# A change to a kernel

A Trainium2 kernel in raw Bass. Each change is traced through the code before it is run; then its result is given, and at the end why.

## The inputs

From the reference program:

~~~python
D_MODEL = 1024
BATCH = 1
SEQ = 256
DEPTH = 1
HEAD_DIM = 128
HEADS_PER_GROUP = 4
DILATED_GROUPS = ((128, 1), (512, 4), (2048, 16))
N_GROUPS = 3
N_ATTN_HEADS = N_GROUPS * HEADS_PER_GROUP
ATTN_QKV_WIDTH = N_ATTN_HEADS * HEAD_DIM
ATTN_OUT_WIDTH = HEADS_PER_GROUP * HEAD_DIM
BAND_BLOCK = 128
LRU_WIDTH = D_MODEL
LRU_HEADS = 4
LRU_HEAD_DIM = LRU_WIDTH // LRU_HEADS
CONV_WIDTH = 4
LRU_C = 8.0
D_FF = 2816
REL_BUCKETS = 32
REL_MAX_DISTANCE = 2048
NORM_EPS = 1e-6
N_BRANCHES = 2
W_IN_COLS = 3 * ATTN_QKV_WIDTH + 2 * LRU_WIDTH + N_BRANCHES * D_MODEL
GRID_W = 64
CTX_LEN = 256
MIX_WIDTH = D_MODEL
RWKV_WIDTH = MIX_WIDTH // 2
HEAD_SIZE = 64
RWKV_HEADS = RWKV_WIDTH // HEAD_SIZE
FNET_WIDTH = MIX_WIDTH - RWKV_WIDTH
FNET_GROUPS = 8
FNET_GROUP_W = FNET_WIDTH // FNET_GROUPS
DECAY_LORA = 64
ICLR_LORA = 64
GATE_LORA = 128
N_DIR = 2
SHIFT_WIDTH = 3 * RWKV_WIDTH + N_DIR * (DECAY_LORA + ICLR_LORA + GATE_LORA)
IN_WIDTH = SHIFT_WIDTH + FNET_WIDTH
TOP_K = 4
def setup_inputs(seed=0):
    out = dict(first_inputs(seed))
    for name, value in second_inputs(seed + 1).items():
        if name != "x":
            out[name + "_2"] = value
    return out
def setup_inputs(seed=0):
    import zlib
    import numpy as np
    out = dict(_drawn_inputs(seed))
    spreads = {}
    factors = {'lru_b_x': 8.0,
     'lru_b_a': 8.0,
     'ffn2_norm_post': 3.153,
     'b_ada_2': 3.713,
     'w2_decay_2': 8.0,
     'a0_2': 3.046,
     'a2_iclr_2': 3.723,
     'r_k_2': 6.254,
     'k_k_2': 3.706,
     'k_a_2': 3.397,
     'gn_g_2': 8.0,
     'gn_b_2': 32.005,
     'b_fno_2': 26.88,
     'b_router_2': 26.603,
     'b1_2': 27.597,
     'b2_2': 8.0,
     'ln2_b_2': 2.806,
     'ln1_b_2': 2.717}
    for name, (base, spread) in spreads.items():
        noise = np.random.default_rng([zlib.crc32(name.encode()), seed]).standard_normal(out[name].shape)
        drawn = base * np.exp(spread * noise) if base else spread * noise
        out[name] = __import__('jax').numpy.asarray(drawn.astype(out[name].dtype))
    for name, factor in factors.items():
        out[name] = (out[name] * factor).astype(out[name].dtype)
    return out
~~~

## The kernel

This version passes the check below. Parts that the changes do not touch are left out, as marked.

~~~python
import math
from contextlib import ExitStack
import concourse.bass as bass
from concourse import mybir
import numpy as np
F32 = mybir.dt.float32
I32 = mybir.dt.int32
U32 = mybir.dt.uint32
ALU = mybir.AluOpType
ACT = mybir.ActivationFunctionType
AX = mybir.AxisListType.X
P = 128
D = 1024
KD = D // P
S = 256
# ... lines 16 to 20 left out
NHD = NG * HG
# ... lines 22 to 24 left out
LH = 8
NEG = -1.0e30
CH = 64
HN = 64
RH = 8
RW = RH * HN
NE = 32
TOPK = 4
BS = 128
# ... lines 34 to 37 left out
RING = 8
SLOT = 3072
# ... lines 40 to 49 left out
N_OUT = N_REC + 3
N_FFN2 = N_OUT + 3
N_ADA = N_FFN2 + 1
ADA = 16
N_IN2 = N_FFN2 + FT + ADA
N_MOE = N_IN2 + 8
def win_slot(i):
    return N_WIN + i + (2 if i >= REC_BEFORE else 0)
def ffn_slot(tag, j):
    return N_FFN1 + j if tag == "f1" else N_FFN2 + j + min(j, ADA)
IN2_TILES = (3, 3, 3, 3, 2, 2, 2, 2)
def expert_blocks():
    singles = [(2 + i,) for i in range(NBIG)]
    pairs = [(r, r + 1) for r in range(2 + NBIG, NE, 2)]
    res, pairs = [], [(0, 1)] + pairs
    for kind in "222122212212221222":
        res.append((singles if kind == "1" else pairs).pop(0))
    assert not singles and not pairs
    return res
BLOCKS = expert_blocks()
NBLK = len(BLOCKS)
CAPACITY = [HALF] * 2 + [BS] * NBIG + [HALF] * (NE - 2 - NBIG)
assert sorted(r for b in BLOCKS for r in b) == list(range(NE))
W1_AT, W2_AT, MTOT = [], [], 0
for _s in range(NBLK + 1):
    if _s < NBLK:
        W1_AT.append(MTOT)
        MTOT += KD * len(BLOCKS[_s])
    if _s:
        W2_AT.append(MTOT)
        MTOT += KD // 2 * len(BLOCKS[_s - 1])
def w1_chunk(s, k, a):
    w = len(BLOCKS[s])
    return W1_AT[s] + 2 * (k // 2 * w + a) + k % 2
def chunk_tables():
    used, landings, landed_in = {}, {}, [0] * MC
    for s in range(NBLK + 1):
        if s < NBLK:
            for k in range(KD):
                for a in range(len(BLOCKS[s])):
                    used[w1_chunk(s, k, a)] = len(used) + 1
        if s:
            for i in range(KD // 2 * len(BLOCKS[s - 1])):
                used[W2_AT[s - 1] + i] = len(used) + 1
    for s in range(NBLK + 1):
        pieces = [W1_AT[s] + i for i in range(0, KD * len(BLOCKS[s]), 2)] if s < NBLK else []
        pieces += [W2_AT[s - 1] + i for i in range(KD // 2 * len(BLOCKS[s - 1]))] if s else []
        for n in pieces:
            landed_in[n % MC] += 1
            landings[n] = landed_in[n % MC]
    return used, landings
USED_AT, LANDINGS = chunk_tables()
def shape_constants():
    f = np.float32
    i = np.arange(P)
    r, c = i[:, None], i[None, :]
    same = (r // CH) == (c // CH)
    cols = {}
    cols["ident"] = np.eye(P)
    ic, jc = (i % CH)[:, None], np.arange(CH)[None, :]
    cols["ident64"] = ic == jc
    for d in (0, 1):
        before = (r < c) if d == 0 else (r > c)
        cols[f"cum_exc{d}"] = -DECAY / 2 * (same & before)
        cols[f"cum_inc{d}"] = -DECAY / 2 * (same & (before | (r == c)))
        cols[f"cum_rem{d}"] = -DECAY / 2 * (same & ~before & (r != c))
        total = [cols[f"cum_{n}{d}"].sum(0)[:, None] for n in ("exc", "inc", "rem")]
        cols[f"base{d}"] = np.concatenate([total[0], total[1], -total[1], total[2]], 1)
        before = (ic < jc) if d == 0 else (ic > jc)
# ... lines 119 to 125 stand in the diff
    k = np.arange(HN)
    ang = 2 * np.pi * np.outer(k, k) / HN
    z = np.zeros((HN, HN))
    blk = lambda m: np.block([[m, z], [z, m]])
    cols["dft_c"] = np.concatenate([blk(np.cos(ang)), blk(np.sin(ang))], 1) / np.sqrt(HN)
    t = np.arange(S)
    ang = 2 * np.pi * ((np.outer(t, t)) % S) / S
    for tt in range(TT):
        cols[f"dft_t{tt}"] = np.cos(ang[tt * P:(tt + 1) * P]) / np.sqrt(S)
        cols[f"dft_s{tt}"] = -np.sin(ang[tt * P:(tt + 1) * P]) / np.sqrt(S)
    cols["earlier"] = r < c
    cols["ones"] = np.ones((P, P))
    cols["slots"] = np.tile(1 + np.arange(3 * BS)[None], (P, 1))
    cols["count"] = np.tile(np.arange(NE)[None], (P, 1))
    e = np.arange(NE)
    key = (NE - 1 - e) + (e < 2) * 65536.0
    cols["key_row"] = np.tile(key[None], (P, 1))
    cols["key_col"] = np.tile(key, 4)[:, None]
    cols["expert"] = np.tile(e, 4)[:, None]
    cols["own"] = (np.arange(P) % NE)[:, None] == np.arange(2)[None]
    cols["room"] = np.tile(BS - np.array(CAPACITY)[None], (P, 1))
    names, at = {}, 0
    for n, a in cols.items():
        names[n] = (at, a.shape[1])
        at += a.shape[1]
    blob = np.concatenate([np.asarray(a, np.float64) for a in cols.values()], 1).astype(f)
    return names, blob
def bias_constants():
    buckets, far = 32, 2048
    dist = 255 - np.arange(EXT)
    half = buckets // 2
    nf = np.maximum(dist, 1).astype(np.float32)
    large = half + (np.log(nf / half) / math.log(far / half) * (buckets - half)).astype(np.int32)
    bucket = np.where(dist < half, dist, np.minimum(large, buckets - 1))
    hot = np.zeros((buckets, NG, EXT), np.float32)
    mask = np.full((1, NG, EXT), NEG, np.float32)
    for g, d in enumerate(DILATION):
        ok = (dist >= 0) & (dist % d == 0) & (dist <= BAND * d)
        hot[bucket[ok], g, np.nonzero(ok)[0]] = 1.0
        mask[0, g, ok] = 0.0
    return hot.reshape(buckets, NG * EXT), mask.reshape(1, NG * EXT)
CONST_AT, CONST_BLOB = shape_constants()
NCONST = CONST_BLOB.shape[1]
BIAS_HOT, BIAS_MASK = bias_constants()
COLUMN_ROWS = [("ffn1_norm_pre", 8), ("mix_norm_pre", 8), ("ffn2_norm_pre", 8), ("conv_w", 32),
               ("conv_b", 8), ("lru_b_x", 8), ("lru_b_a", 8), ("lru_a_param", 8), ("mu_shift_2", 16),
               ("c_2", 8), ("c_ctx_2", 8), ("b_fno_2", 4), ("b_ada_2", 48), ("ln0_g_2", 8), ("ln0_b_2", 8), ("ln1_g_2", 8), ("ln1_b_2", 8)]
ROWS_ACT = 6
COL_AT, _n = {}, 0
for _name, _rows in COLUMN_ROWS:
    if _n // P != (_n + _rows - 1) // P:
        _n = -(-_n // P) * P
    COL_AT[_name] = _n
    _n += _rows
NCOLS = _n
assert NCOLS <= 2 * P
SHARED = {
    "pe_1": (("cols_tp", 2), ("ext_mm", 12), ("qk", 16), ("v", 4), ("att_scores", 8), ("lru", 14), ("rec2", 9),
             ("attb", 6), ("recb", 5), ("ctx_tp", 4), ("gate_tp", 1), ("hT2_tp", 4), ("in2", 12), ("xcs_mm", 8), ("spec_mm", 4), ("fno_mm", 4),
             ("rw_tp1", 1), ("out2_1", 2), ("rw_tp0", 1), ("out2_0", 2), ("h2_tp1", 2), ("fold_mm", 1), ("logits1", 1), ("h2_tp0", 2), ("logits0", 1),
             ("ranks_mm", 1), ("totals_mm", 1), ("ids_mm", 1), ("turned", 1), ("sorted_mm", 1)),
    "act_1": (("sp_exp", 1), ("qk_out0", 12), ("v_out0", 4), ("att_exp", 8), ("gate_out", 10), ("lru_gate", 16),
              ("lru_tanh", 8), ("lru_square", 8), ("lru_sqrt", 1), ("gate_out2", 14), ("cs", 2), ("hT2_ctx", 8), ("hT2_act", 12), ("p_read", 20), ("lora", 2), ("xcs", 8), ("spec", 4),
              ("fno", 4), ("catT", 2), ("h2T1", 8), ("fold_pairs", 1), ("h2T0", 4), ("ek", 2), ("mask4", 1)),
    "dve_1": (("cols", 3), ("ext", 12), ("qk_out1", 12), ("v_out1", 4), ("att_scored", 8), ("decay8", 1),
              ("lru_gx", 8), ("lru_ratio", 8), ("recT", 1), ("att_merged", 8), ("rec_merged", 8),
              ("modT", 2), ("fold", 4), ("gate_rows", 1), ("hT2", 4), ("cmu", 3), ("x0", 2), ("lat_shift", 16), ("gate_lora", 1), ("xhat", 2), ("h2T0d", 4), ("top", 1), ("mask", 1), ("ranked", 1),
              ("sel0", 1), ("perm", 1), ("xs0", 4), ("cnt", 1), ("GT", 1), ("rkT", 1), ("acc0", 2), ("sorted", 1), ("b2g", 1)),
    "dve_2": (("att_max", 8), ("xc", 8), ("log_a", 8), ("gw", 1)),
# ... lines 195 to 209 left out
def build(nc, x, out):
    with ExitStack() as ctx:
# ... lines 212 to 218 left out
        def up(name):
            shared, base = EVENT.get(name, (name, 0))
            counted[name] = counted.get(name, 0) + 1
            if shared != name:
                counted[shared] = counted.get(shared, 0) + 1
                assert counted[shared] == base + counted[name], name
            return sems(name), 1
        def at(name, n):
            return sems(name), n + EVENT.get(name, (name, 0))[1]
        def now(name):
            return at(name, counted[name])
# ... lines 230 to 235 left out
        cols = sb("cols", [P, NCOLS])
        stat = sb("stat", [P, 64])
        arena = sb("arena", [P, AW])
        ps = ctx.enter_context(nc.psum_tensor("ps", [P, 8, 512], F32))
        shear = nc.dram_tensor("shear", [NHD, P, EXT], F32, kind="Internal")
        def k_(name, lo=0, n=None, rows=P):
            pos, w = CONST_AT[name]
            return const[0:rows, pos + lo:pos + lo + (w if n is None else n)]
        ident = k_("ident")
        def col(name, i=0, n=1):
            return cols[:, COL_AT[name] + i:COL_AT[name] + i + n]
# ... lines 247 to 276 left out
        catT, rw, state = area(arena, [[P, 8, S], [P, TT, RW], [P, 2, RH // 2, HN]], 9216)
# ... lines 278 to 285 left out
        HP = RH // 2
        (tok_c, tok_l, sgm, av, kd0, Rt, Kt, Bt, BT, KT, ME, Zs, WU, FTs, dec, y0, y1, bonus, kds) = area(
            ringf, [[P, 6, RW], [P, 8, RW], [P, RW], [P, RW], [P, RW], [P, RW], [P, RW], [P, RW], [P, HP, P], [P, HP, P],
                    [P, 2 * RH, HN], [P, RH, HN], [P, RH, 2 * HN], [P, 2 * HP, HN], [P, 2 * HP, HN], [P, RW], [P, RW], [P, 2, RW], [P, RW]],
            0, RING * SLOT)
        pairs_of = [[P, 2, HP, P], [P, 2, RH, HN], [P, 2, RH, HN], [P, 2, RH, HN], [P, 2, RW], [P, 2, RW]]
        AR, MbT, MkT, TI, AXs, BK = zip(area(ringf, pairs_of, 17408, RING * SLOT), area(arena, pairs_of, 0, 12 * 2 * S))
# ... lines 293 to 354 left out
        def send(e, n):
# ... lines 356 to 360 left out
            for dst, src in loads[n]:
                e.dma_start(dst, src).then_inc(sems(f"w_landed{n % RING}"), 16)
# ... lines 363 to 369 left out
        def root_ahead_act(a):
            a.activation(stat[:, 63:64], k_("ident", 0, 1), ACT.Sqrt)
# ... lines 372 to 398 left out
        def pre_out_dve(d, tag, gain, b):
            tt, k0 = b // 2, 4 * (b % 2)
            d.wait_ge(*at("xn_tp", nth(PRES, tag, 4, b + 1)))
            d.tensor_tensor(uT[:, k0:k0 + 4, tt * P:(tt + 1) * P], ps[:, b, :].rearrange("p (a b) -> p a b", b=P),
                            col(gain, k0, 4).unsqueeze(2).to_broadcast([P, 4, P]), ALU.mult).then_inc(*up("uT"))
# ... lines 404 to 448 left out
        def first_norm_act(a):
# ... lines 450 to 454 left out
            a.wait_ge(*at("cols", 1))
# ... lines 456 to 574 left out
        def setup_pe(pe):
            pe.wait_ge(*at("row0_in", 16))
            pe.wait_ge(*at("const_in", 16))
            pe.transpose(ps[:, 7, 0:8], rows[0:8, 0, :], k_("ident", 0, 8, 8)).then_inc(*up("cols_tp"))
        def setup_end_pe(pe):
            pe.wait_ge(*at("rows_in_a", 16 * (ROWS_ACT - 1)))
            pe.wait_ge(*at("rows_in_p", 16 * (len(COLUMN_ROWS) - ROWS_ACT)))
            pe.transpose(ps[:, 2, 0:ROWS_A], rows[0:ROWS_A, 0, :], k_("ident", 0, ROWS_A, ROWS_A))
            pe.transpose(ps[:, 2, P:P + ROWS_B], rows[0:ROWS_B, 1, :], k_("ident", 0, ROWS_B, ROWS_B)).then_inc(*up("cols_tp"))
        def bias_pe(pe, i):
            if 0 <= i < NHD:
# ... lines 586 to 588 left out
                elif i == 0:
                    pe.wait_ge(*at("cols", 3))
                pe.matmul(ps[:, 2 + i % 2, 0:EXT], table_sb[:, i:i + 1].to_broadcast([32, P]),
                                      hot[:, (i // HG) * EXT:(i // HG + 1) * EXT], start=True, stop=True).then_inc(*up("ext_mm"))
        def setup_dve(d):
            d.wait_ge(*at("cols_tp", 1))
            d.tensor_copy(cols[:, 0:8], ps[:, 7, 0:8]).then_inc(*up("cols"))
            d.wait_ge(*now("cols"))
        def setup_end_dve(d):
            d.wait_ge(*at("cols_tp", 2))
            d.tensor_copy(cols[:, P:NCOLS], ps[:, 2, P:NCOLS]).then_inc(*up("cols"))
            d.tensor_copy(cols[:, 8:ROWS_A], ps[:, 2, 8:ROWS_A]).then_inc(*up("cols"))
            d.wait_ge(*now("cols"))
# ... lines 602 to 635 left out
        def qkv_out(e, copy, parity):
            e.wait_ge(*at("ext_out", 16 * NHD))
            for t in QK:
                if t[1] % 2 == parity:
                    tile_done(e, "qk", t)
                    dst = qT if t[1] < NHD else kT
                    copy(dst[:, t[1] % NHD, :], ps[:, t[1] % 4, 0:S]).then_inc(*up(f"qk_out{parity}"))
# ... lines 643 to 828 left out
            d.tensor_scalar_add(y, z, 2.0).then_inc(*up("dve_own"))
# ... lines 830 to 832 left out
            d.tensor_tensor(y, y, z, ALU.mult).then_inc(*up("dve_own"))
            d.wait_ge(*now("dve_own"))
            d.tensor_tensor(y2, y, y, ALU.mult).then_inc(*up("dve_own"))
# ... lines 836 to 839 left out
                d.tensor_tensor(acc, acc, y2, ALU.mult).then_inc(*up("dve_own"))
                d.wait_ge(*now("dve_own"))
                d.tensor_scalar_add(acc, acc, 1.0 / c).then_inc(*up("dve_own"))
                d.wait_ge(*now("dve_own"))
            d.tensor_tensor(acc, acc, y, ALU.mult).then_inc(*up("dve_own"))
# ... lines 845 to 847 left out
            d.scalar_tensor_tensor(acc, acc, 2.0, m8, ALU.mult, ALU.add).then_inc(*up("dve_own"))
# ... lines 849 to 864 left out
                    d.scalar_tensor_tensor(xc[:, j, :], xrs[j][:, i:i + S], cw[i], xc[:, j, :], ALU.mult, ALU.add).then_inc(*up("dve_own"))
# ... lines 866 to 882 left out
            d.tensor_tensor(lt[:, :, :], lt[:, :, :], xc[:, :, :], ALU.mult).then_inc(*up("dve_own"))
            d.wait_ge(*now("dve_own"))
            for j in range(LH):
                d.tensor_tensor_scan(lb[:, j, :], la[:, j, :], lt[:, j, :], 0.0, ALU.mult, ALU.add).then_inc(*up("dve_own"))
# ... lines 887 to 894 left out
                d.tensor_tensor(gates[:, 8 + t[1], :], ps[:, branch_bank(t[1]), 0:S], gates[:, 8 + t[1], :], ALU.mult).then_inc(*up("dve_own"))
# ... lines 896 to 904 left out
        def rec_act(a):
# ... lines 906 to 914 left out
            for t in LRU_G:
                tile_done(a, "lru", t)
                dst = lb if t[1] < LH else la
                a.activation(dst[:, t[1] % LH, :], ps[:, lru_bank(t[1]), 0:S], ACT.Sigmoid,
# ... lines 919 to 932 left out
        def ln_dve(d, nth_ln, src, dst, gain, shift, s0=32):
# ... lines 934 to 947 left out
            for i in range(n):
                d.tensor_scalar(dst[i], src[i], mv[:, 2 * i:2 * i + 1], rs[:, i:i + 1], ALU.subtract, ALU.mult).then_inc(*up("dve_own"))
                d.wait_ge(*now("dve_own"))
                d.tensor_tensor(dst[i], dst[i], gain, ALU.mult).then_inc(*up("dve_own"))
                d.wait_ge(*now("dve_own"))
                d.tensor_tensor(dst[i], dst[i], shift, ALU.add).then_inc(*up("ln_x"))
# ... lines 954 to 958 left out
        def load2_pool(p):
            e = p
            def get(dst, src, name="in2_const"):
                e.dma_start(dst, src).then_inc(sems(name), 16)
# ... lines 963 to 967 left out
            for dst, name in ((w0b, "w0_2"), (a0b, "a0_2")):
                get(dst.rearrange("p d c -> p (d c)"), x[name][0].rearrange("d c -> (d c)").partition_broadcast(P))
            for dst, name in ((kkb, "k_k_2"), (kab, "k_a_2"), (gngb, "gn_g_2"), (gnbb, "gn_b_2")):
                get(dst, x[name][0].partition_broadcast(P))
# ... lines 972 to 998 left out
        def ada_pe(pe, i):
# ... lines 1000 to 1004 left out
            for c in range(3):
                t = 3 * i + c
                for m in ada_both(i):
                    ins = pe.matmul(ps[:, 2, 2 * t + m:2 * t + m + 1], ada_sum[:, i % 2, m, c * P:(c + 1) * P], k_("ones", 0, 1), start=True, stop=True)
# ... lines 1009 to 1146 left out
        def in2_act(a):
            a.wait_ge(*at("cols", 3))
# ... lines 1149 to 1151 left out
        def in2_shift_act(a):
            a.wait_ge(*at("cmu", 3))
            for t in IN2:
                i = t[1]
                if i == 18:
                    a.activation(stat[:, 63:64], k_("ident", 0, 1), ACT.Tanh)
# ... lines 1158 to 1179 left out
        def in2_dve(d):
# ... lines 1181 to 1186 left out
                d.tensor_tensor(h[:, tt, :], h[:, tt, :], ln0g, ALU.mult).then_inc(*up("dve_own"))
# ... lines 1188 to 1190 left out
            for t in IN2[:16]:
# ... lines 1192 to 1195 left out
                for dst, src in ((o[:, GW:S], s_[:, 0:S - GW]), (o[:, 0:S - GW], s_[:, GW:S]),
                                 (og[:, :, 1:GW], sg_[:, :, 0:GW - 1])):
                    d.tensor_tensor(dst, dst, src, ALU.add).then_inc(*up("dve_own"))
# ... lines 1199 to 1215 left out
        def spectrum_pe(pe):
            pe.wait_ge(*at("p_read", 20))
            for i in range(8):
# ... lines 1219 to 1221 left out
                pe.matmul(ps[:, 4 + i % 4, 0:2 * P], fT[:, f, tt * P:(tt + 1) * P], k_("dft_c"), start=True, stop=True).then_inc(*up("xcs_mm"))
        def positions_pe(pe):
            pe.wait_ge(*at("xcs", 8))
            for f in range(4):
                for tt in range(TT):
                    for part, name in ((0, f"dft_t{tt}"), (1, f"dft_s{tt}")):
                        ins = pe.matmul(ps[:, 4 + f, 0:S], XCS[:, tt, f, part * P:(part + 1) * P], k_(name),
# ... lines 1229 to 1252 left out
        NV = len(VISITS)
# ... lines 1254 to 1258 left out
        id64 = k_("ident64")
# ... lines 1260 to 1270 left out
        def halves(b, lo, n=HP * HN):
            return ps[:, b:b + 2, lo:lo + n]
# ... lines 1273 to 1300 left out
        def section_act(a, sec):
            nb = SPREAD[sec]
            for g, (i, what) in enumerate(GROUPS[sec]):
                if what != 1:
                    a.wait_ge(*at("tok_tp", 4 * sec + g + 1))
                    dst = gt[i] if what == "g" else tokv(sec, i, what)
                    a.activation(dst, ps[:, g % nb, :], ACT.Copy).then_inc(*up("tok_a"))
# ... lines 1308 to 1319 left out
            d.tensor_tensor(kk, tokv(sec, tl, 1), kkb, ALU.mult).then_inc(*up("dve_own"))
            d.wait_ge(*now("dve_own"))
            d.tensor_tensor(y1, kk, kk, ALU.mult).then_inc(*up("dve_own"))
            d.wait_ge(*now("dve_own"))
            d.tensor_reduce(stat[:, 16 + 8 * tl:24 + 8 * tl], heads(y1), AX, ALU.add).then_inc(*up("kk_ss"))
        def unit_keys_end_dve(d, sec):
            d.wait_ge(*at("kk_root", sec + 1))
            d.tensor_scalar(stat[:, 16:32], stat[:, 16:32], 1e-12, 2.0, ALU.max, ALU.mult).then_inc(*up("dve_own"))
            d.wait_ge(*now("dve_own"))
            d.reciprocal(stat[:, 16:32], stat[:, 16:32]).then_inc(*up("dve_own"))
            d.wait_ge(*now("dve_own"))
            for tl in range(2):
                kk = heads(tokv(sec, tl, 3))
                s8 = stat[:, 16 + 8 * tl:24 + 8 * tl]
                d.tensor_tensor(kk, kk, s8.unsqueeze(2).to_broadcast([P, RH, HN]), ALU.mult).then_inc(*up("kk"))
            d.wait_ge(*now("kk"))
        def decay_banks(v):
            return (6, 7) if v else (2, 3)
        def nth_ex(v, name):
            return 4 * v + max(v - 4, 0) + ("AKRPC" if lat(v) else "AKPC").index(name) + 1
        def decay_pe(pe, v):
            sec, dr, tl = VISITS[v]
            c0 = sec * S + tl * P
            dl = slice(dr * HN, (dr + 1) * HN)
            b0, b1 = decay_banks(v)
            if v >= 2:
                pe.wait_ge(*at("Tlast", 2 * (v - 2) + 2))
            elif v:
                pe.wait_ge(*at("fno", 4))
            pe.matmul(ps[:, b0, :], pT[dl, 12, c0:c0 + P], w2d[dl, :], start=True, stop=True).then_inc(*up("wl"))
            pe.matmul(ps[:, b1, :], pT[dl, 13, c0:c0 + P], a2i[dl, :], start=True, stop=True).then_inc(*up("al"))
        def sums_pe(pe, v):
            dr = VISITS[v][1]
            pe.wait_ge(*at("sg", v + 1))
            pe.wait_ge(*at("al_sum", v + 1))
            if v >= 2:
                pe.wait_ge(*at("S", 2 * (v - 2) + 2))
            for b, name in ((2, "exc"), (3, "inc")):
                pe.matmul(ps[:, b, :], k_(f"cum_{name}{dr}"), sgm, start=True, stop=True).then_inc(*up("cums"))
        def sums_end_pe(pe, v):
            dr = VISITS[v][1]
            if v - 2 >= 4:
                pe.wait_ge(*at("y_in", v - 2 - 3))
            pe.matmul(ps[:, 0, :], k_(f"cum_rem{dr}"), sgm, start=True, stop=True).then_inc(*up("cums"))
            for q in range(HP):
                ins = pe.matmul(ps[:, 1, 2 * q:2 * q + 2], sgm[:, q * P:(q + 1) * P], k_("chunks"), start=True, stop=True)
            ins.then_inc(*up("cums"))
        def turn_pe(pe, v, names):
            row = {"A": (2, AXs[v % 2][:, 0, :], "A"), "B": (3, Bt, "R" if lat(v) else "K"), "K": (0, Kt, "P"), "R": (1, Rt, "C")}
            for name in names:
                b, src, read = row[name]
                pe.wait_ge(*at("ex", nth_ex(v, read)))
                pe.wait_ge(*at("row", nth_row(v, name)))
                for q in range(HP):
                    ins = pe.transpose(ps[:, b, q * P:(q + 1) * P], src[:, q * P:(q + 1) * P], ident)
                ins.then_inc(*up("row_tp"))
        def with_rows(pe, v, columns):
            ar, wd = AR[v % 2], 2 if lat(v) else 1
            for q in range(HP):
                for b in range(2):
                    for c in range(2):
                        hb = slice(b * HN, (b + 1) * HN)
                        o = ps[CHUNKS[c], b, :].rearrange("p (a q n) -> p a q n", a=2, q=HP)[:, 0:wd, q, :]
                        ins = pe.matmul(o, columns[hb, q, CHUNKS[c]], ar[hb, 0:wd, q, CHUNKS[c]], start=True, stop=True)
            return ins
        def products_pe(pe, v):
            pe.wait_ge(*at("col", nth_row(v, "R" if lat(v) else "K")))
            if not lat(v):
                pe.wait_ge(*at("ex", nth_ex(v, "C")))
            with_rows(pe, v, BT).then_inc(*up("Mb_mm"))
            for q in range(HP):
                for b in range(2):
                    for c in range(2):
                        hb = slice(b * HN, (b + 1) * HN)
                        ins = pe.matmul(ps[CHUNKS[c], 2 + b, q * HN:(q + 1) * HN], AR[v % 2][hb, 0, q, CHUNKS[c]], BT[hb, q, CHUNKS[c]],
                                        start=True, stop=True)
            ins.then_inc(*up("Ti_mm"))
        def products_end_pe(pe, v):
            pe.wait_ge(*at("Mb", 2 * v + 2))
            with_rows(pe, v, KT).then_inc(*up("Mk_mm"))
        def known_pe(pe, v):
            sec, _, tl = VISITS[v]
            pe.wait_ge(*at("Mk", v + 1))
            pe.wait_ge(*at("T0", v + 1))
            for q, b in PAIRS:
                for rows_ in CHUNKS:
                    ins = pe.matmul(ps[rows_, 2, head(q, b)], MkT[v % 2][rows_, 0, HP * b + q, :], tokv(sec, tl, 2)[rows_, head(q, b)],
                                    start=True, stop=True)
            ins.then_inc(*up("X_mm"))
        def level_z_pe(pe, v, l):
            n = NL * v + l
            pe.wait_ge(*at("ME", n + 1))
            if l == 0:
                pe.wait_ge(*at("T0", v + 1))
            for g in range(2):
                if l:
                    pe.wait_ge(*at("Tn", 2 * ((NL - 1) * v + l - 1) + g + 1))
                for q in range(HP):
                    s_ = HP * g + q
                    for rows_ in CHUNKS:
                        ins = pe.matmul(ps[rows_, 4 + g, q * HN:(q + 1) * HN], ME[rows_, (n % 2) * RH + s_, :], TI[v % 2][rows_, 0, s_, :],
                                        start=True, stop=True)
                ins.then_inc(*up("Z_mm"))
        def level_t_pe(pe, v, l):
            n = NL * v + l
            for g in range(2):
                pe.wait_ge(*at("Z", 2 * n + g + 1))
                if l == 0 and v + 1 < NV:
                    pe.wait_ge(*at("wl_sum", v + 2))
                    pe.wait_ge(*at("al_sum", v + 2))
                elif l == 0:
                    pe.wait_ge(*at("Tlast", 2 * (v - 1) + g + 1))
                for q in range(HP):
                    s_ = HP * g + q
                    if l < NL - 1:
                        for rows_ in CHUNKS:
                            pe.matmul(ps[rows_, 6 + g, q * HN:(q + 1) * HN], TI[v % 2][rows_, 1, s_, :], Zs[rows_, s_, :],
                                      start=True, stop=True)
                    for rows_ in CHUNKS:
                        ins = pe.matmul(ps[rows_, 6 + g, (HP + q) * HN:(HP + q + 1) * HN], Zs[rows_, s_, :], TI[v % 2][rows_, 1, s_, :],
                                        start=True, stop=True)
                ins.then_inc(*up("T_mm"))
        def solve_pe(pe, v):
            pe.wait_ge(*at("X", v + 1))
            for g in range(2):
                pe.wait_ge(*at("Tlast", 2 * v + g + 1))
                for q in range(HP):
                    for rows_ in CHUNKS:
                        ins = pe.matmul(ps[rows_, g, q * P:(q + 1) * P], TI[v % 2][rows_, 1, HP * g + q, :], AXs[v % 2][rows_, :, head(q, g)],
                                        start=True, stop=True)
                ins.then_inc(*up("WU_mm"))
        def gains_pe(pe, v):
            sec, _, tl = VISITS[v]
            V, bk = tokv(sec, tl, 2), BK[v % 2]
            pe.wait_ge(*at("WU", 2 * v + 2))
            pe.wait_ge(*at("rem_rows", v + 1))
            if v + 1 < NV:
                pe.wait_ge(*at("X", v + 2))
            for q, b in PAIRS:
                for c, rows_ in enumerate(CHUNKS):
                    pe.matmul(ps[CHUNKS[b], 2 + c, q * HN:(q + 1) * HN], WU[rows_, HP * b + q, 0:HN], bk[rows_, 0, head(q, b)], start=True, stop=True)
            for q, b in PAIRS:
                o = slice((HP + q) * HN, (HP + q + 1) * HN)
                for c, rows_ in enumerate(CHUNKS):
                    pe.matmul(ps[CHUNKS[b], 2 + c, o], bk[rows_, 0, head(q, b)], WU[rows_, HP * b + q, HN:2 * HN],
                              start=(q == 0), stop=False, skip_group_check=True)
                for c, rows_ in enumerate(CHUNKS):
                    ins = pe.matmul(ps[CHUNKS[b], 2 + c, o], bk[rows_, 1, head(q, b)], V[rows_, head(q, b)],
                                    start=False, stop=False, skip_group_check=True)
            ins.then_inc(*up("FG_mm"))
        def queries_pe(pe, v):
            for q, b in PAIRS:
                for c, rows_ in enumerate(CHUNKS):
                    s_ = HP * b + q
                    ins = pe.matmul(ps[CHUNKS[b], c, q * HN:(q + 1) * HN], WU[rows_, s_, 0:HN], MbT[v % 2][rows_, 1, s_, :], start=True, stop=True)
            ins.then_inc(*up("Q_mm"))
        def within_pe(pe, v):
            sec, _, tl = VISITS[v]
            V, mb, mk = tokv(sec, tl, 2), MbT[v % 2], MkT[v % 2]
# ... lines 1479 to 1524 left out
        def rwkv_pe(pe):
# ... lines 1526 to 1538 left out
            for v in range(NV + 1):
                this, before, after = v < NV, v > 0, v + 1 < NV
                out_ = before and lat(v - 1)
# ... lines 1542 to 1544 left out
                if before:
# ... lines 1546 to 1552 left out
                if before:
# ... lines 1554 to 1564 left out
                if before:
# ... lines 1566 to 1570 left out
                if before:
# ... lines 1572 to 1601 left out
        def sums_act(a, v):
            dr, q = VISITS[v][1], v % 2
            a.wait_ge(*at("cums", 4 * v + 1))
            a.activation(AXs[q][:, 0, :], ps[:, 2, :], ACT.Exp, bias=k_(f"base{dr}", 0, 1)).then_inc(*up("ex"))
            a.wait_ge(*at("cums", 4 * v + 2))
            a.activation(Kt, ps[:, 3, :], ACT.Exp, bias=k_(f"base{dr}", 2, 1), scale=-1.0).then_inc(*up("ex"))
        def sums_end_act(a, v):
            dr, q = VISITS[v][1], v % 2
            if lat(v):
                a.activation(Rt, ps[:, 3, :], ACT.Exp, bias=k_(f"base{dr}", 1, 1)).then_inc(*up("ex"))
            a.wait_ge(*at("cums", 4 * v + 3))
            a.activation(BK[q][:, 1, :], ps[:, 0, :], ACT.Exp, bias=k_(f"base{dr}", 3, 1)).then_inc(*up("ex"))
            a.wait_ge(*at("cums", 4 * v + 4))
            a.activation(pcs[q], ps[:, 1, 0:2 * HP].rearrange("p (q c) -> p q c", c=2), ACT.Exp, bias=k_("base_all")).then_inc(*up("ex"))
        def turn_act(a, v, names):
            q = v % 2
            col_ = {"A": (2, AR[q][:, 0, :, :]), "B": (3, BT), "K": (0, KT), "R": (1, AR[q][:, 1, :, :])}
            for name in names:
                b, dst = col_[name]
                a.wait_ge(*at("row_tp", nth_row(v, name)))
                a.activation(dst, ps[:, b, :].rearrange("p (q n) -> p q n", n=P), ACT.Copy).then_inc(*up("col"))
# ... lines 1623 to 1628 left out
                a.activation(Zs[:, HP * g:HP * (g + 1), :], ps[:, 4 + g, 0:HP * HN].rearrange("p (q n) -> p q n", n=HN), ACT.Copy).then_inc(*up("Z"))
        def solve_act(a, v):
            for g in range(2):
                a.wait_ge(*at("WU_mm", 2 * v + g + 1))
                a.activation(WU[:, HP * g:HP * (g + 1), :], ps[:, g, :].rearrange("p (q n) -> p q n", n=P), ACT.Copy).then_inc(*up("WU"))
        def step_act(a, v, i):
            if (v, i) == (NV - 1, 1):
                return
            dr = VISITS[v][1]
            c = i if dr == 0 else 1 - i
            a.wait_ge(*at("S_mm", 2 * v + i + 1))
            a.activation(state[:, dr, :, :], ps[:, 2 + c, HP * HN:2 * HP * HN].rearrange("p (q n) -> p q n", n=HN), ACT.Copy).then_inc(*up("S"))
        def norm_act(a, v):
            a.wait_ge(*at("y_in", v - 3))
            a.activation(y1, y0, ACT.Square).then_inc(*up("gn_sq"))
        def norm_root_act(a, v):
            a.wait_ge(*at("gn_var", v - 3))
            a.activation(stat[:, 48:56], stat[:, 40:48], ACT.Sqrt).then_inc(*up("gn_root"))
        def rwkv_act(a):
            spectrum_act(a)
            section_act(a, 0)
            unit_keys_act(a, 0)
            decay_act(a, 0)
            positions_act(a)
            sums_act(a, 0)
            sums_end_act(a, 0)
            groups_act(a)
            turn_act(a, 0, "ABK")
            decay_act(a, 1)
            for v in range(NV + 1):
                this, before, after = v < NV, v > 0, v + 1 < NV
                out_ = before and lat(v - 1)
                if this:
                    level_act(a, v, 0)
                    known_act(a, v)
                if before:
                    solve_act(a, v - 1)
                else:
                    section_act(a, 1)
                if this:
                    level_act(a, v, 1)
                if before:
                    step_act(a, v - 1, 0)
                if this:
                    level_act(a, v, 2)
                if before:
                    step_act(a, v - 1, 1)
                if after:
                    sums_act(a, v + 1)
                if this:
                    level_act(a, v, 3)
                if out_:
                    norm_act(a, v - 1)
                if after:
                    sums_end_act(a, v + 1)
                    turn_act(a, v + 1, "ABK")
                if this:
                    level_act(a, v, 4)
                if after and lat(v + 1):
                    turn_act(a, v + 1, "R")
                if v == 2:
                    unit_keys_act(a, 1)
                if out_:
                    norm_root_act(a, v - 1)
                if v + 2 < NV:
                    decay_act(a, v + 2)
        def rwkv_pool(p):
            for v in range(NV):
                p.wait_ge(*at("Mb", 2 * v + 2))
                for l in range(NL):
# ... lines 1699 to 1704 stand in the diff
            dr = VISITS[v][1]
            b0, b1 = decay_banks(v)
            d.wait_ge(*at("wl", v + 1))
            d.tensor_tensor(sgm, ps[:, b0, :], w0b[:, dr, :], ALU.add).then_inc(*up("wl_sum"))
            d.wait_ge(*at("al", v + 1))
            d.tensor_tensor(av, ps[:, b1, :], a0b[:, dr, :], ALU.add).then_inc(*up("al_sum"))
        def rates_dve(d, v):
            sec, dr, tl = VISITS[v]
            d.wait_ge(*at("rate", v + 1))
            d.scalar_tensor_tensor(kd[v % 2], av, -1.0, kab, ALU.add, ALU.mult).then_inc(*up("dve_own"))
            d.wait_ge(*at("kk", 2 * sec + 2))
            d.scalar_tensor_tensor(BK[v % 2][:, 0, :], av, 1.0, tokv(sec, tl, 3), ALU.add, ALU.mult).then_inc(*up("bb"))
            d.wait_ge(*now("dve_own"))
            d.scalar_tensor_tensor(kd[v % 2], kd[v % 2], 1.0, tokv(sec, tl, 1), ALU.add, ALU.mult).then_inc(*up("kd"))
        def rows_dve(d, v):
            sec, dr, tl = VISITS[v]
            q = v % 2
            a_ = AXs[q][:, 0, :]
            d.wait_ge(*at("ex", nth_ex(v, "A")))
            d.scalar_tensor_tensor(a_, tokv(sec, tl, 3), -2.0, a_, ALU.mult, ALU.mult).then_inc(*up("row"))
            d.wait_ge(*at("ex", nth_ex(v, "K")))
            d.wait_ge(*at("bb", v + 1))
            d.tensor_tensor(Bt, BK[q][:, 0, :], Kt, ALU.mult).then_inc(*up("row"))
            d.wait_ge(*at("kd", v + 1))
            d.tensor_tensor(Kt, kd[q], Kt, ALU.mult).then_inc(*up("row"))
        def read_row_dve(d, v):
            sec, dr, tl = VISITS[v]
            d.wait_ge(*at("ex", nth_ex(v, "R")))
            d.tensor_tensor(Rt, tokv(sec, tl, 0), Rt, ALU.mult).then_inc(*up("row"))
        def remaining_dve(d, v):
            bb, rem = BK[v % 2][:, 0, :], BK[v % 2][:, 1, :]
            d.wait_ge(*at("ex", nth_ex(v, "P")))
            d.tensor_tensor(bb, bb, rem, ALU.mult).then_inc(*up("dve_own"))
            d.tensor_tensor(rem, kd[v % 2], rem, ALU.mult).then_inc(*up("rem_rows"))
        def masks_dve(d, v):
# ... lines 1740 to 1757 stand in the diff
            for b in range(2):
                ins = masked(MkT[q], b)
            ins.then_inc(*up("Mk"))
        def level_dve(d, v, l):
            for g in range(2):
                d.wait_ge(*at("T_mm", 2 * (NL * v + l) + g + 1))
                hq = slice(HP * g, HP * (g + 1))
                t_ = ps[:, 6 + g, :].rearrange("p (a q n) -> p a q n", a=2, q=HP)
                if l < NL - 1:
                    d.tensor_tensor(TI[v % 2][:, :, hq, :], TI[v % 2][:, :, hq, :], t_, ALU.add).then_inc(*up("Tn"))
                else:
                    d.wait_ge(*now("Tn"))
                    d.tensor_tensor(TI[v % 2][:, 1, hq, :], TI[v % 2][:, 1, hq, :], t_[:, 1], ALU.add).then_inc(*up("Tlast"))
        def decayed_dve(d, v):
            d.tensor_tensor(dec.rearrange("p (c q) n -> p c q n", c=2), id64.unsqueeze(1).unsqueeze(1).to_broadcast([P, 2, HP, HN]),
                            pcs[v % 2].rearrange("p q c -> p c q").unsqueeze(3).to_broadcast([P, 2, HP, HN]), ALU.mult).then_inc(*up("dve_own"))
            d.wait_ge(*now("dve_own"))
        def local_dve(d, v):
            dr = VISITS[v][1]
            d.wait_ge(*at("FG_mm", v + 1))
            for c in (0, 1) if dr == 0 else (1, 0):
                hq = slice(HP * c, HP * (c + 1))
                d.tensor_tensor(FTs[:, hq, :], dec[:, hq, :], ps[:, 2 + c, 0:HP * HN].rearrange("p (q n) -> p q n", n=HN), ALU.add).then_inc(*up("F"))
            if lat(v):
                d.wait_ge(*at("yl_mm", v - 3))
                r_ = AR[v % 2][:, 1, :, :].rearrange("p q (c n) -> p c q n", c=2)
                d.tensor_tensor(r_, r_, halves(0, 0).rearrange("p c (q n) -> p c q n", n=HN), ALU.add).then_inc(*up("QT"))
        s8, m8, r8, b8 = stat[:, 32:40], stat[:, 40:48], stat[:, 48:56], stat[:, 56:64]
        def wide8(ap):
            return ap.unsqueeze(2).to_broadcast([P, RH, HN])
        def bonus_dve(d, v):
            sec, dr, tl = VISITS[v]
            o = bonus[:, v % 2, :]
            d.wait_ge(*at("kd", v + 1))
            d.tensor_tensor(o, tokv(sec, tl, 0), kd[v % 2], ALU.mult).then_inc(*up("dve_own"))
            d.wait_ge(*now("dve_own"))
            d.tensor_tensor(o, o, rkb[:, dr, :], ALU.mult).then_inc(*up("rk"))
        def bonus_end_dve(d, v):
            sec, dr, tl = VISITS[v]
            o = bonus[:, v % 2, :]
            d.wait_ge(*at("rk", v - 3))
            d.tensor_reduce(b8, heads(o), AX, ALU.add).then_inc(*up("dve_own"))
            d.wait_ge(*now("dve_own"))
            d.tensor_tensor(heads(o), heads(tokv(sec, tl, 2)), wide8(b8), ALU.mult).then_inc(*up("dve_own"))
        def centre_dve(d, v):
            yv = halves(0, HP * HN).rearrange("p b (q n) -> p q b n", n=HN)
            s4 = s8.rearrange("p (q b) -> p q b", b=2)
            d.wait_ge(*at("y", v - 3))
            d.tensor_reduce(s4, yv, AX, ALU.add).then_inc(*up("dve_own"))
            d.wait_ge(*now("dve_own"))
            d.tensor_scalar_mul(s8, s8, 1.0 / HN).then_inc(*up("dve_own"))
            d.wait_ge(*now("dve_own"))
            d.tensor_tensor(y0.rearrange("p (q b n) -> p q b n", b=2, n=HN), yv, s4.unsqueeze(3).to_broadcast([P, HP, 2, HN]),
                            ALU.subtract).then_inc(*up("y_in"))
        def spread_dve(d, v):
            d.wait_ge(*at("gn_sq", v - 3))
            d.tensor_reduce(m8, heads(y1), AX, ALU.add).then_inc(*up("dve_own"))
            d.wait_ge(*now("dve_own"))
            d.tensor_scalar(m8, m8, 1.0 / HN, GN_EPS, ALU.mult, ALU.add).then_inc(*up("gn_var"))
        def output_ahead_dve(d, v):
            sec, dr, tl = VISITS[v]
            tt, o, g = d.tensor_tensor, bonus[:, v % 2, :], y1s
            tt(g, gngb, gt[v - 4], ALU.mult).then_inc(*up("dve_own"))
            tt(o, o, gnbb, ALU.add).then_inc(*up("dve_own"))
            d.wait_ge(*now("dve_own"))
            tt(o, o, gt[v - 4], ALU.mult).then_inc(*up("dve_own"))
            d.wait_ge(*now("dve_own"))
            tt(rw[:, tl, :], rw[:, tl, :], o, ALU.add).then_inc(*up("dve_own"))
        def output_last_dve(d, v):
# ... lines 1827 to 1861 left out
        def rwkv_dve(d):
            d.wait_ge(*at("lora", 2))
            d.tensor_scalar(pT[:, 14:16, S:2 * S], pT[:, 14:16, S:2 * S], 0.5, 0.5, ALU.mult, ALU.add).then_inc(*up("gate_lora"))
            d.tensor_scalar_mul(kab, kab, 0.5).then_inc(*up("dve_own"))
# ... lines 1866 to 1878 left out
            for v in range(NV + 1):
                this, before, after = v < NV, v > 0, v + 1 < NV
                out_ = before and lat(v - 1)
                if not before:
# ... lines 1883 to 1887 left out
                if before:
# ... lines 1889 to 1892 left out
                elif before and v - 2 >= 4:
# ... lines 1894 to 1931 left out
        def load_moe(e):
            def get(dst, src, name="moe_const"):
                e.dma_start(dst, src).then_inc(sems(name), 16)
# ... lines 1935 to 1957 left out
        def mid_pe(pe):
# ... lines 1959 to 1991 left out
            bias_up_pe(pe, [k_("own", r, 1) for r in BLOCKS[0]])
            pe.wait_ge(*at("mask", 1))
            mm(ps[:, 4, 0:NE], k_("earlier"), mask[:, 0, :], start=True, stop=True)
            mm(ps[:, 4, NE:2 * NE], k_("ones"), mask[:, 0, :], start=True, stop=False)
            mm(ps[:, 4, NE:2 * NE], k_("earlier"), mask[:, 1, :], start=False, stop=True).then_inc(*up("ranks_mm"))
            mm(ps[:, 5, 0:NE], k_("ones"), mask[:, 0, :], start=True, stop=False)
            mm(ps[:, 5, 0:NE], k_("ones"), mask[:, 1, :], start=False, stop=True)
# ... lines 1999 to 2001 left out
            for tt in range(TT):
                ins = mm(ps[:, 5, NE:NE + 1], mask4[:, tt, :], k_("ones", 0, 1), start=(tt == 0), stop=(tt == 1))
            ins.then_inc(*up("totals_mm"))
            pe.wait_ge(*at("perm", 1))
            mm(ps[0:1, 4, 0:NE], k_("expert", 0, 1, NE), perm[0:NE, :], start=True, stop=True)
# ... lines 2007 to 2021 left out
        def folded_act(a, dst, src, k, fold_=fold1):
            return a.activation(dst, src, ACT.Identity, bias=fold_[:, 1, k:k + 1], scale=fold_[:, 0, k:k + 1])
        def folded_dve(d, dst, src, k, fold_=fold1):
            return d.tensor_scalar(dst, src, fold_[:, 0, k:k + 1], fold_[:, 1, k:k + 1], ALU.mult, ALU.add)
# ... lines 2026 to 2032 left out
        def mid_act(a):
# ... lines 2034 to 2052 left out
            act(mask4.rearrange("p t (r e) -> p t r e", e=NE), mask.unsqueeze(2).to_broadcast([P, TT, 4, NE]), ACT.Copy).then_inc(*up("mask4"))
# ... lines 2054 to 2059 left out
                d.tensor_tensor(gated2[:, half(nh)], ps[:, 4 + 2 * tt + nh, :], rowb[:, 0, half(nh)], ALU.mult).then_inc(*up("dve_own"))
# ... lines 2061 to 2074 left out
        def mid_dve(d):
# ... lines 2076 to 2084 left out
            count = k_("count")
            every = [P, TT, TOPK, NE]
            d.wait_ge(*at("logits1", 1))
            d.wait_ge(*at("logits0", 1))
            tt_(lg, ps[:, 7, 0:TT * NE].rearrange("p (t e) -> p t e", e=NE), brb.unsqueeze(1).to_broadcast([P, TT, NE]), ALU.add).then_inc(*up("dve_own"))
# ... lines 2090 to 2095 left out
            tt_(ek, top[:, :, 0:TOPK], top[:, :, 0:1].to_broadcast([P, TT, TOPK]), ALU.subtract).then_inc(*up("top"))
            d.wait_ge(*now("dve_own"))
            d.tensor_copy(idxf, idx).then_inc(*up("dve_own"))
            d.wait_ge(*now("dve_own"))
            tt_(eq, count.unsqueeze(1).unsqueeze(1).to_broadcast(every), idxf[:, :, 0:TOPK].unsqueeze(3).to_broadcast(every), ALU.is_equal).then_inc(*up("dve_own"))
# ... lines 2101 to 2109 left out
            d.tensor_reduce(es, ek, AX, ALU.add).then_inc(*up("dve_own"))
# ... lines 2111 to 2113 left out
            tt_(ek, ek, es.unsqueeze(2).to_broadcast([P, TT, TOPK]), ALU.mult).then_inc(*up("dve_own"))
            d.wait_ge(*now("dve_own"))
            tt_(eq, eq, ek.unsqueeze(3).to_broadcast(every), ALU.mult).then_inc(*up("dve_own"))
# ... lines 2117 to 2122 left out
            stt(keys, ps[:, 5, 0:NE], float(NE), k_("key_row"), ALU.mult, ALU.add).then_inc(*up("dve_own"))
            d.tensor_copy(ccol, ps[:, 5, NE:NE + 1]).then_inc(*up("dve_own"))
            d.wait_ge(*now("dve_own"))
            stt(rank, ccol, float(NE), k_("key_col"), ALU.mult, ALU.add).then_inc(*up("dve_own"))
# ... lines 2127 to 2129 left out
            d.tensor_reduce(rank, keys, AX, ALU.add).then_inc(*up("dve_own"))
# ... lines 2131 to 2137 left out
            tt_(keys[0:1, :], ps[0:1, 4, NE:2 * NE], k_("room", 0, NE, 1), ALU.add).then_inc(*up("dve_own"))
            d.wait_ge(*now("dve_own"))
            d.tensor_reduce(stat[0:1, 61:62], keys[0:1, :], AX, ALU.max).then_inc(*up("dve_own"))
# ... lines 2141 to 2152 left out
            d.tensor_copy(rks[:, :, :], ps[:, 4, 0:2 * NE].rearrange("p (a b) -> p a b", b=NE)).then_inc(*up("dve_own"))
# ... lines 2154 to 2238 left out
        def bias_up_pe(pe, columns):
            w = P // len(columns)
            for q in range(4):
                rows_ = slice(q * NE, (q + 1) * NE)
                for a, c in enumerate(columns):
                    pe.matmul(ps[a * w:(a + 1) * w, q, :], c[rows_, :].to_broadcast([NE, w]), b1q[rows_, :], start=True, stop=False)
# ... lines 2245 to 2287 left out
        def moe_pe(pe, turns):
# ... lines 2289 to 2297 left out
            def first(s):
# ... lines 2299 to 2336 left out
            for s in range(NBLK + 1):
                if s < NBLK:
                    first(s)
# ... lines 2340 to 2430 left out
        def select(d, s, ranks, gates_, part):
# ... lines 2432 to 2436 left out
            if part == 0:
                return d.tensor_tensor(to, k_("slots", 0, n).unsqueeze(1).unsqueeze(1).to_broadcast(shape),
                                       ranks[:, :, lo:hi].unsqueeze(3).to_broadcast(shape), ALU.is_equal)
            return d.tensor_tensor(to, sel.rearrange("p t (a n) -> p t a n", a=w), gates_[:, :, lo:hi].unsqueeze(3).to_broadcast(shape), ALU.mult)
# ... lines 2441 to 2444 left out
        def moe_dve(d, turns):
# ... lines 2446 to 2469 left out
            for s in range(NBLK + 1):
# ... lines 2471 to 2473 left out
                if s:
                    if s == NBLK:
                        most = most_tokens(d)
                        tt_(rks[:, :, :], rks[:, :, :], k_("room").unsqueeze(1).to_broadcast([P, TT, NE]), ALU.add).then_inc(sems("shifted"), 1)
# ... lines 2478 to 2592 left out
        def _(a):
# ... lines 2594 to 2602 left out
            a.wait_ge(*at("cols", 3))
# ... lines 2604 to 2682 left out
    arrays.update(const=CONST_BLOB, hot=BIAS_HOT, mask=BIAS_MASK)
# ... lines 2684 to 2689 left out
~~~

## The check

Each version is built for the chip and then run in the instruction-level simulator with its race detector on. The run must end, and the outputs must be finite and agree with the reference within bounds. A version can fail by a data race, a semaphore race, a deadlock, NaN or inf, wrong values, a read of memory that it has not written, or a refusal by the build. The simulator fills memory that was never written with NaN and refuses most reads of bytes that still belong to an earlier tile. The race detector takes semaphore waits and drains, with what follows from them, as order. Queue order serves between TensorE's matmuls and transposes, except in the row-tile case below; on another engine it does not order a compute instruction's write after an earlier compute instruction's read, whatever the distance. It also counts as data races, when nothing orders them, two engines on one PSUM bank and 32-partition quadrant, reads included; two matmuls from different row tiles of one tiling mode into one bank and quadrant; and two Pool instructions in which different Q7 cores both read or both write the same 16 partitions, the cores being counted from each operand's start partition. A wait on an engine's compute instruction covers its earlier compute instructions. Most reads of SBUF or PSUM bytes last written under another tensor's name are refused, padding included.

## Change 1, to the kernel above

~~~diff
--- before.py
+++ after.py
@@ -119,7 +119,8 @@
         cols[f"pair{d}"] = np.concatenate([before, before | (ic == jc)], 1)
         after = (ic > jc) if d == 0 else (ic < jc)
         cols[f"first{d}"] = after & ((ic // 2) == (jc // 2))
-    for b in (1, 2, 4, 8, 16, 32):
+        cols[f"near{d}"] = before & ((ic // 2) == (jc // 2))
+    for b in (2, 4, 8, 16, 32):
         cols[f"lev{b}"] = ((ic // (2 * b)) == (jc // (2 * b))) & ((ic // b) != (jc // b))
     cols["chunks"] = -DECAY / 2 * ((r // CH) == np.arange(2)[None, :])
     cols["base_all"] = np.full((P, 1), -DECAY / 2 * CH)
@@ -1699,6 +1700,8 @@
                     n = NL * v + l
                     if n >= 2:
                         p.wait_ge(*at("Z_mm", 2 * (n - 1)))
+                    if l == 1:
+                        p.wait_ge(*at("T0", v + 1))
                     p.tensor_tensor(ME[:, (n % 2) * RH:(n % 2 + 1) * RH, :], MbT[v % 2][:, 0, :, :],
                                     k_(f"lev{LEVELS[l]}").unsqueeze(1).to_broadcast([P, RH, HN]), ALU.mult).then_inc(*up("ME"))
         def decay_dve(d, v):
@@ -1740,18 +1743,18 @@
             sec, dr, tl = VISITS[v]
             q, wd = v % 2, 2 if lat(v) else 1
             pair = k_(f"pair{dr}").rearrange("p (a n) -> p a n", n=HN)[:, 0:wd, :].unsqueeze(2).to_broadcast([P, wd, HP, HN])
-            every = [P, RH, HN]
             def masked(dst, b):
                 return d.tensor_tensor(dst[:, 0:wd, HP * b:HP * (b + 1), :],
                                        ps[:, b, :].rearrange("p (a q n) -> p a q n", a=2, q=HP)[:, 0:wd], pair, ALU.mult)
             d.wait_ge(*at("Mb_mm", v + 1))
             for b in range(2):
                 masked(MbT[q], b).then_inc(*up("Mb"))
+            def inner(dst, b, name):
+                d.tensor_tensor(dst.rearrange("p (b q) n -> p b q n", b=2), halves(b, 0).rearrange("p b (q n) -> p b q n", n=HN),
+                                k_(name).unsqueeze(1).unsqueeze(1).to_broadcast([P, 2, HP, HN]), ALU.mult).then_inc(*up("dve_own"))
+            inner(TI[q][:, 1, :, :], 0, f"near{dr}")
             d.wait_ge(*at("Ti_mm", v + 1))
-            d.tensor_tensor(TI[q][:, 0, :, :].rearrange("p (b q) n -> p b q n", b=2), halves(2, 0).rearrange("p b (q n) -> p b q n", n=HN),
-                            k_(f"first{dr}").unsqueeze(1).unsqueeze(1).to_broadcast([P, 2, HP, HN]), ALU.mult).then_inc(*up("dve_own"))
-            d.wait_ge(*now("Mb"))
-            d.tensor_tensor(TI[q][:, 1, :, :], MbT[q][:, 0, :, :], k_("lev1").unsqueeze(1).to_broadcast(every), ALU.mult).then_inc(*up("dve_own"))
+            inner(TI[q][:, 0, :, :], 2, f"first{dr}")
             d.wait_ge(*now("dve_own"))
             d.tensor_tensor(TI[q], TI[q], id64.unsqueeze(1).unsqueeze(1).to_broadcast([P, 2, RH, HN]), ALU.add).then_inc(*up("T0"))
             d.wait_ge(*at("Mk_mm", v + 1))
~~~

### Trace

1. The diff, hunk by hunk.
- Constants: adds `near0` and `near1` ([128, 64] each) to the blob and drops `lev1`.
- `rwkv_pool`: at `l == 1`, adds a wait on `T0` at `v+1`.
- `masks_dve`: drops `every`. TI[q][:, 1] is now built from `halves(0, 0)` (PSUM banks 0 and 1, columns 0:256) times `near{dr}`, before the `Ti_mm` wait. TI[q][:, 0] still comes from banks 2 and 3. The wait `now("Mb")` and the read of MbT go away.

2. Constants. For d=0, `before` is ic < jc, and `near0` keeps pairs with ic//2 == jc//2, that is (0,1), (2,3) and so on. The old product was `MbT[q][:, 0]`, already masked by `pair{d}` whose first half is `before`, times `lev1`, which keeps same-pair entries off the diagonal. The two masks multiply to `near0`; d=1 mirrors it. `names` positions are computed from the dict, so offsets follow. Net width is 2*64 - 64 = 64 columns, 256 bytes per partition. The surviving name lookup is `lev{LEVELS[l]}`. `LEVELS` is left out, but level calls run l = 0..4, five levels, matching 2, 4, 8, 16, 32. Nothing printed asks for `lev1` any more.

3. Shapes and values of `inner`. `ps[:, 0:2, 0:256]` viewed as (b, q, n) has shape [128, 2, 4, 64]; the destination `TI[q][:, 1]` split as (b q) has slots HP*b+q, which is the index `masked` uses for MbT. `with_rows` lays each bank as (a q n) with a=2, so a=0 occupies columns 0:256, written in both chunk halves even when wd=1. No unwritten column is read. The operands are one PSUM tensor and one SBUF constant, so the single-PSUM-input rule holds, and the output is SBUF.

4. Does the earlier write of TI[q][:, 1] overtake its visit v-2 readers? The last printed reader is `solve_pe(v-2)`. The DVE has waited for `Mb_mm` at v+1, and a wait on a PE instruction covers the earlier ones. `Mb_mm` and `Ti_mm` are both raised inside `products_pe`, with only PE products between them, so moving ahead of `Ti_mm` drops no TI reader. That order holds.

5. The two `dve_own` increments. `inner(... 0 ...)` and `inner(... 2 ...)` write different halves of TI; the following `now("dve_own")` precedes the id64 add that reads both. The dropped `now("Mb")` protected only the removed MbT read. Pool and `products_end_pe` wait on `Mb` 2v+2 themselves.

6. Can the Pool wait hang? For v=0, l=1, Pool needs T0 = 1. T0 needs `Mb_mm` 1, `Ti_mm` 1 and DVE work, none of which needs ME of level 1. `level_z_pe(0, 0)` needs ME = 1, already issued at l=0. At the last v the dependencies have the same shape. No cycle appears, and `T0` gains just one more waiter.

7. Who next writes banks 0 and 1 after the new read? `products_end_pe` does: `pe.wait_ge(*at("Mb", 2 * v + 2))` and then `with_rows(pe, v, KT)`, whose output is `ps[CHUNKS[c], b, :]` for b = 0, 1. These are the same banks, columns and quadrants.
On DVE the sequence for v=0 is: `masked` b=0 (Mb=1), `masked` b=1 (Mb=2), then `inner` reading banks 0 and 1 (`dve_own`), then the `Ti_mm` wait, `inner` on banks 2 and 3, the add (T0=1), then the wait for `Mk_mm`.
PE is released at Mb=2, before `inner` has necessarily started its read. Before the change, Mb=2 followed the last DVE read of the two banks; now another read stands behind it. The same holds for v=1 (Mb=4) and every later visit.

8. Does another wait on PE order `Mk_mm` after that read? T0 at v+1 would, since `inner` precedes it. The PE waits on T0 sit in `known_pe` and `level_z_pe` at l=0. `known_pe` first waits for `Mk` v+1, which requires `Mk_mm`, so it comes after `products_end_pe`. `level_z_pe(v, 0)` could precede it, but `rwkv_pe`'s call order is left out. If it did, its `ME` wait, which Pool raises only after `Mb` 2v+2, would make the `Mb` wait in `products_end_pe` redundant. That explicit wait suggests the products end is issued directly behind `Mb`. The function's own lines hold nothing that covers the third read.

9. What would the overlap count as? The Trainium skill's PSUM page says any two engines touching one bank and 32-partition quadrant at once collide, with no arbitration, and says to guard by semaphore. Here PE writes the very bytes DVE reads, so it is both a write after a read and a bank conflict. DVE issue order does not help, because the semaphore fires from the earlier instruction.

10. Remaining readers of TI. `level_z_pe` l=0 waits T0 for half 0, and `level_t_pe` follows Z for half 1, so both halves arrive in order.

11. Weighing. Masks, shapes, constants and the Pool wait are sound. The weak place is the new DVE read of banks 0 and 1 behind the `Mb` increment that releases the `Mk_mm` writes. Only an unprinted earlier `level_z_pe(v, 0)` on PE would order it. The forecast is a data race on PSUM banks 0 and 1, with some doubt left by the omitted call order.

Verdict before the run: it fails with a data race (chance of passing: 27 in 100).

### Result

The version failed with a data race.

~~~text
PsumBankConflict: PSUM bank conflict (core 0): PE WRITE(ps) and the earlier DVE READ(ps) both use PSUM bank 0, partitions 0-31, and nothing orders them: the earlier instruction is DVE instruction #614 and engine PE is only synchronized with DVE instructions through #613.
Prior Instruction I-4999 : DVE TensorTensor out=[dt.float32@ring_set+20992:[[24576, 128], [1, 512]]] in=[dt.float32@ps_set:[[4096, 128], [512, 2], [1, 256]], dt.float32@const_set+772:[[3823, 128], [0, 2], [0, 4], [1, 64]]] op=AluOpType.mult  update:S[dve_own]++1
Current Instruction I-9013 :  PE Matmult wait:S[Mb]>=2 out=[dt.float32@ps_set:[[4096, 64], [1, 64]]] in=[dt.float32@ring_set+17408:[[24576, 64], [1, 64]], dt.float32@ring_set+10752:[[24576, 64], [1, 64]]] start_tensor_calc=True stop_tensor_calc=True tile_size=(64, 64) tile_position=(0, 0) 
~~~

## Trying a fix

Step 7 found it: DVE #614 (I-4999) is the `near` read of banks 0 and 1, #613 the second `masked` write, raising `Mb` to 2; I-9013 opens `with_rows(pe, v, KT)` on that count. Issuing the read before both `Mb` increments lets the existing wait cover it.

~~~diff
--- before.py
+++ after.py
@@ -1748,10 +1748,10 @@
                                        ps[:, b, :].rearrange("p (a q n) -> p a q n", a=2, q=HP)[:, 0:wd], pair, ALU.mult)
             d.wait_ge(*at("Mb_mm", v + 1))
-            for b in range(2):
-                masked(MbT[q], b).then_inc(*up("Mb"))
             def inner(dst, b, name):
                 d.tensor_tensor(dst.rearrange("p (b q) n -> p b q n", b=2), halves(b, 0).rearrange("p b (q n) -> p b q n", n=HN),
                                 k_(name).unsqueeze(1).unsqueeze(1).to_broadcast([P, 2, HP, HN]), ALU.mult).then_inc(*up("dve_own"))
             inner(TI[q][:, 1, :, :], 0, f"near{dr}")
+            for b in range(2):
+                masked(MbT[q], b).then_inc(*up("Mb"))
             d.wait_ge(*at("Ti_mm", v + 1))
             inner(TI[q][:, 0, :, :], 2, f"first{dr}")
~~~

At `Mb` 2v+2 all three DVE reads of banks 0 and 1 are then covered, at every visit. `Mb_mm` still precedes them, and `now("dve_own")` still precedes the `id64` add. No semaphore count or space total changes, no wait is added, and the `Mb` increments move past no wait, so no new cycle arises. The remaining risk is a second fault that the first hid, such as in the omitted call order or the added `T0` wait; it looks small. Chance of passing: 88 in 100.

The patched version passed the check.

The run confirms that the cure holds in the simulator; the patched version was not run on a chip. The `near` product still reads PSUM. Given up: the `near` product can no longer follow the `Mb` increments, so Pool's first level product of each visit, which does not need it, waits for it too; the later ones already stood behind it through the wait on `T0`. The change's added Pool wait on `T0` was not tested alone.

## Why change 1 failed

The check's text decides it: two engines on one PSUM bank and 32-partition quadrant need an order, reads included. Before the change, the wait for `Mb` at 2v+2 in `products_end_pe` was enough. The last printed DVE read of the two banks before it carried the second `Mb` increment, and TI's second half came from MbT in SBUF. A chip could be harmed too, where the accesses overlap in time: the Trainium skill's PSUM page says such a collision is not arbitrated and can give wrong reads.

The trace in hindsight. Step 7 decided it and holds. Step 8 left open whether `level_z_pe(v, 0)`, which waits `T0`, precedes the products end; the result settles that nothing ordered the pair in visit 0. Steps 4 and 6 rested partly on left-out call order (`rwkv_pe`, and for step 6 `rwkv_dve` too) and step 2 on the left-out `LEVELS`; the pass of the patched version supports them in the simulator only. No second fault was named.

To carry over. When a product is rebuilt from PSUM instead of an SBUF copy, check that the next access by another engine to the same bank and 32-partition quadrant is ordered after the new last read, through a wait that covers that read or something ordered after it; a wait that covers only an earlier instruction is not enough.
